# A change to a kernel

A Trainium2 kernel in Tile for eight cores. Each change is traced through the code before it is run; then its result is given, and at the end why.

## The inputs

From the reference program:

~~~python
D_MODEL = 1024
BATCH = 1
SEQ = 256
DEPTH = 2
GRID_W = 64
CTX_LEN = 256
ROPE_BASE = 10000.0
ROPE_DIM = 64
ROPE_FREQS = ROPE_DIM // 4
NORM_EPS = 1e-6
MASK_VALUE = -1e30
DIFF_HEADS = 4
DIFF_DIM = 64
DIFF_VDIM = 2 * DIFF_DIM
DIFF_QBLOCK = 128
HGRN_HEADS = 4
HGRN_DK = 128
HGRN_DV = 128
HGRN_CHUNK = 64
SWA_Q_HEADS = 8
SWA_KV_HEADS = 2
SWA_GROUP = SWA_Q_HEADS // SWA_KV_HEADS
SWA_DIM = 64
WINDOW = 128
SWA_BLOCK = 128
BRANCH_WIDTH = 512
N_BRANCHES = 3
D_FF = 4 * D_MODEL
SPLIT_SIZES = (DIFF_HEADS * 2 * DIFF_DIM, DIFF_HEADS * 2 * DIFF_DIM, DIFF_HEADS * DIFF_VDIM,
               HGRN_HEADS * HGRN_DK, HGRN_HEADS * HGRN_DK, HGRN_HEADS * HGRN_DK,
               HGRN_HEADS * HGRN_DV, HGRN_HEADS * HGRN_DV,
               SWA_Q_HEADS * SWA_DIM, SWA_KV_HEADS * SWA_DIM, SWA_KV_HEADS * SWA_DIM,
               N_BRANCHES * D_MODEL)
IN_WIDTH = sum(SPLIT_SIZES)
F32 = jnp.float32
kernel_name = "hybrid_diffattn_hgrn2_swa_dit"
def setup_float32(seed: int = 0) -> dict:
    key = jax.random.key(0)
    ks = jax.random.split(key, 17)
    def nrm(k, shape, scale):
        return jax.random.normal(k, shape, F32) * scale
    return {
        "x": nrm(ks[0], (BATCH, SEQ, D_MODEL), 1.0),
        "c": nrm(ks[1], (BATCH, D_MODEL), 1.0),
        "ctx": nrm(ks[2], (BATCH, CTX_LEN, D_MODEL), 1.0),
        "c_ctx": nrm(ks[3], (D_MODEL,), 1.0),
        "w_ada": nrm(ks[4], (DEPTH, D_MODEL, 6 * D_MODEL), 0.5 * D_MODEL ** -0.5),
        "b_ada": nrm(ks[5], (DEPTH, 6 * D_MODEL), 0.01),
        "norm_g": 1.0 + nrm(ks[6], (DEPTH, 4, D_MODEL), 0.02),
        "w_in": nrm(ks[7], (DEPTH, D_MODEL, IN_WIDTH), D_MODEL ** -0.5),
        "diff_lambda": nrm(ks[8], (DEPTH, 4, DIFF_DIM), 0.1),
        "diff_subln": 1.0 + nrm(ks[9], (DEPTH, DIFF_VDIM), 0.02),
        "hgrn_lb": nrm(ks[10], (DEPTH, 2, HGRN_HEADS * HGRN_DK), 0.1),
        "hgrn_norm": 1.0 + nrm(ks[11], (DEPTH, HGRN_DV), 0.02),
        "swa_sink": nrm(ks[12], (DEPTH, SWA_Q_HEADS), 0.5),
        "w_branch": nrm(ks[13], (DEPTH, N_BRANCHES, BRANCH_WIDTH, D_MODEL), BRANCH_WIDTH ** -0.5),
        "w_out": nrm(ks[14], (DEPTH, D_MODEL, D_MODEL), D_MODEL ** -0.5),
        "w_mlp_up": nrm(ks[15], (DEPTH, D_MODEL, D_FF), D_MODEL ** -0.5),
        "w_mlp_down": nrm(ks[16], (DEPTH, D_FF, D_MODEL), D_FF ** -0.5),
    }
def setup_float32(seed=0):
    import zlib
    import numpy as np
    out = dict(_drawn_inputs(seed))
    spreads = {}
    factors = {'norm_g': 3.203,
     'diff_lambda': 4.901,
     'diff_subln': 8.0,
     'hgrn_lb': 8.0,
     'hgrn_norm': 8.0,
     'swa_sink': 8.0}
    for name, (base, spread) in spreads.items():
        noise = np.random.default_rng([zlib.crc32(name.encode()), seed]).standard_normal(out[name].shape)
        drawn = base * np.exp(spread * noise) if base else spread * noise
        out[name] = __import__('jax').numpy.asarray(drawn.astype(out[name].dtype))
    for name, factor in factors.items():
        out[name] = (out[name] * factor).astype(out[name].dtype)
    return out
def setup_inputs():
    return {k: jnp.asarray(v).astype(jnp.bfloat16) for k, v in setup_float32(0).items()}
~~~

## The kernel

This version passes the check below. Parts that the changes do not touch are left out, as marked.

~~~python
import math
import numpy as np
import ml_dtypes
import concourse.bass as bass
import concourse.tile as tile
from concourse import mybir
BF = mybir.dt.bfloat16
F32 = mybir.dt.float32
F16 = mybir.dt.float16
U16 = mybir.dt.uint16
ACT = mybir.ActivationFunctionType
OP = mybir.AluOpType
# ... lines 13 to 17 left out
def _consts():
# ... lines 19 to 39 left out
    for m in (64, 32, 16, 8, 4):
# ... lines 41 to 45 left out
        masks.append((same & ~up_s & up_t).astype(np.float32))
# ... lines 47 to 50 left out
    mats.append(w)
    masks.append((same & (s <= t)).astype(np.float32))
# ... lines 53 to 62 left out
    for b_ in range(2):
        ind[idx, b_, 2 * (idx % 16) + b_] = 1.0
# ... lines 65 to 73 stand in the diff
    dr = pid % 2
    kvh = pid // 4
    pool = tc.alloc_tile_pool(name="main", bufs=1) if False else None
    with tc.sbuf_pool(name="w", bufs=1) as wp, tc.sbuf_pool(name="a", bufs=1) as ap, \
            tc.sbuf_pool(name="wk", bufs=2) as kp, tc.sbuf_pool(name="wq", bufs=4) as qp, tc.psum_pool(name="ps", bufs=8) as pp, \
            tc.manual_schedule(engines={mybir.EngineType.PE, mybir.EngineType.Activation, mybir.EngineType.DVE, mybir.EngineType.SP}):
        def ps(dt=F32):
            return pp.tile([128, 512], F32, name="ps", tag="b") if dt == F32 else pp.tile([128, 1024], BF, name="psb", tag="b")
        def bc(a, axis, n):
            a = a.unsqueeze(axis)
            shp = list(a.shape)
            shp[axis] = n
            return a.to_broadcast(shp)
        def dma(out, in_, gate=None):
            r = nc.sync.dma_start(out=out, in_=in_)
            if gate is not None:
                tc.add_manual_dep(r.ins, gate.ins.name, mybir.DependencyInfo(mybir.DependencyClass.Sync, mybir.DependencyReason.DATA), reason="prefetch window")
# ... lines 91 to 144 left out
        T.transpose(out=t1[:, 0:16], in_=prc[:], identity=ident[0:16, 0:16])
# ... lines 146 to 148 left out
        V.tensor_scalar(out=cc_[:], in0=t1[:, 0:16], scalar1=-80.0, scalar2=None, op0=OP.max)
        S.activation(out=ce[:], in_=cc_[:], func=ACT.Exp, scale=-1.0)
        V.tensor_scalar(out=ce[:], in0=ce[:], scalar1=1.0, scalar2=None, op0=OP.add)
        V.reciprocal(out=ct[:], in_=ce[:])
        cact = wp.tile([128, 8, 2], BF, name="cact")
        V.tensor_tensor(out=cact[:], in0=ct[:].rearrange("p (s k) -> p k s", s=2), in1=t1[:, 0:16].rearrange("p (s k) -> p k s", s=2), op=OP.mult)
        def ada_cols(ws):
            t = ps()
            for j, w in enumerate(ws):
                for k in range(8):
                    T.matmul(t[:, 2 * j:2 * j + 2], lhsT=w(k), rhs=cact[:, k, :], start=k == 0, stop=k == 7)
# ... lines 160 to 163 left out
        def exchange(pairs, **pat):
            with tc.collective(replica_groups=GROUPS, shared_outs=[o for o, _ in pairs], sems=len(pairs)) as cc:
                for (o, i), sem in zip(pairs, cc.sems):
# ... lines 167 to 172 stand in the diff
            exchange(pairs, rearrange=pat)
        def mod_tables(raw, l, ch, n, name):
# ... lines 175 to 177 left out
            last["mod"] = V.tensor_tensor(out=sh[:], in0=raw[:, 0:8, :], in1=bc(bT[:, o:o + 8], 2, 2), op=OP.add)
# ... lines 179 to 182 left out
        mods = {}
        last = {}
# ... lines 185 to 190 left out
        h0 = [ap.tile([128, 8, 256], BF, name=f"h0{q}", tag=f"hTa{q}") for q in range(2)]
# ... lines 192 to 238 left out
        T.transpose(out=t1[:, 0:96], in_=pr1[:], identity=ident[0:96, 0:96])
        T.transpose(out=t1[:, 128:192], in_=pr2[0:64, :], identity=ident[0:64, 0:64])
        V.tensor_copy(out=bT[:], in_=t1[:, 0:96])
        V.tensor_copy(out=gT[:, 0:64], in_=t1[:, 128:192])
        in_rstd(1)
        in_diag(1)
        mods[0, 0] = mod_tables(mAg[:].rearrange("p r (c s) -> p (r c) s", s=2), 0, 0, 0, "00")
# ... lines 246 to 254 left out
        def load_mlp(l, gate=None):
# ... lines 256 to 273 left out
        sink = wp.tile([128, 2], BF, name="sink")
# ... lines 275 to 286 left out
        for h in range(2):
            for q, nm in enumerate(("ctx", "x")):
                dma(out=xs[q * 64 + h * 32:q * 64 + h * 32 + 32, :], in_=ins[nm][0, bass.ds(pid * 32, 32), h * 512:(h + 1) * 512])
# ... lines 290 to 293 left out
        merge_w = {0: load_merge(0)}
        merge_w[0][2]((2,))
        mlp_w = {}
        sinkf = wp.tile([128, 2], F32, name="sinkf")
        lamp = ap.tile([128, 2, 2, 64], F32, name="lamp", tag="gr")
        lams = wp.tile([128, 4], F32, name="lams")
        lame = wp.tile([128, 4], F32, name="lame")
        sgn = wp.tile([128, 2], F32, name="sgn")
        lbd = wp.tile([128, 128], F32, name="lbd")
        lb1 = wp.tile([128, 128], F32, name="lb1")
        olb1 = wp.tile([128, 128], F32, name="olb1")
        ysc = wp.tile([128, 4], F32, name="ysc")
        def scalars():
            V.tensor_copy(out=sinkf[:], in_=sink[:])
            for l in range(2):
                V.tensor_tensor(out=lamp[:, l], in0=lamr[:, l, 0::2, :], in1=lamr[:, l, 1::2, :], op=OP.mult)
            V.tensor_reduce(out=lams[:], in_=lamp[:].rearrange("p l v d -> p (l v) d"), axis=AX.X, op=OP.add)
            S.activation(out=lame[:], in_=lams[:], func=ACT.Exp)
            yield
            for l in range(2):
                li = 0.8 - 0.6 * math.exp(-0.3 * l)
                V.tensor_tensor(out=sgn[:, l:l + 1], in0=lame[:, 2 * l + 1:2 * l + 2], in1=lame[:, 2 * l:2 * l + 1], op=OP.subtract)
                V.tensor_scalar(out=sgn[:, l:l + 1], in0=sgn[:, l:l + 1], scalar1=-li, scalar2=bw, op0=OP.add, op1=OP.mult)
                V.tensor_tensor(out=sgn[:, l:l + 1], in0=sgn[:, l:l + 1], in1=fw, op=OP.add)
            yield
        def bounds():
            V.tensor_tensor(out=lbd[:], in0=lbr[:, 1, :], in1=lbr[:, 0, :], op=OP.subtract)
            V.tensor_scalar(out=lbd[:], in0=lbd[:], scalar1=-80.0, scalar2=None, op0=OP.max)
            S.activation(out=lbd[:], in_=lbd[:], func=ACT.Exp, scale=-1.0)
            V.tensor_scalar(out=olb1[:], in0=lbd[:], scalar1=1.0, scalar2=None, op0=OP.add)
            V.reciprocal(out=lb1[:], in_=olb1[:])
            V.tensor_scalar(out=olb1[:], in0=lb1[:], scalar1=-1.0, scalar2=1.0, op0=OP.mult, op1=OP.add)
        def readout_scales():
            t = ps(BF)
            T.transpose(out=t[:, 0:68], in_=pr2[:], identity=ident[0:68, 0:68])
            V.tensor_copy(out=gT[:, 64:68], in_=t[:, 64:68])
            for l in range(2):
                li = 0.8 - 0.6 * math.exp(-0.3 * l)
                V.tensor_scalar(out=ysc[:, 2 * l:2 * l + 1], in0=gT[:, 64 + l:65 + l], scalar1=0.5 * (1.0 - li), scalar2=None, op0=OP.mult)
                V.tensor_scalar(out=ysc[:, 2 * l + 1:2 * l + 2], in0=gT[:, 66 + l:67 + l], scalar1=0.25, scalar2=None, op0=OP.mult)
        xr = ap.tile([128, 512], F32, name="xr")
        ROWS = {(0, 1): slice(0, 128), (0,): slice(0, 64), (1,): slice(64, 128)}
        def stats_of(sg):
            R = ROWS[sg]
            st = kp.tile([128, 4], F32, name=f"st{sg[-1]}")
            sq = ap.tile([128, 512], BF, name=f"sq{sg[0]}")
            S.activation(out=sq[R], in_=xr[R], func=ACT.Square, accum_out=st[R, 3:4])
            return st
        def residual(sg, y, g2, st, norm=True):
# ... lines 343 to 348 left out
            S.activation(out=sq, in_=y, func=ACT.Square, accum_out=st[R, 0:1])
# ... lines 350 to 352 left out
            T.matmul(t[:, 0:1], lhsT=pair(R), rhs=st[R, 0:1], start=True, stop=True)
# ... lines 354 to 372 left out
            def update():
                V.scalar_tensor_tensor(out=x, in0=w, scalar=r[:, 0:1], in1=x, op0=OP.mult, op1=OP.add)
# ... lines 375 to 394 left out
            def add(q, e):
                last["h"] = V.tensor_tensor(out=mine[q][:, 2 * e:2 * e + 2], in0=tmp[q][:, 2 * e:2 * e + 2], in1=pj(sh, e, q), op=OP.add)
# ... lines 397 to 410 left out
            last["ada"] = V.tensor_copy(out=m1[:], in_=ada_cols(tiles_of(wad1, 4) + tiles_of(wad2, 2))[:, 0:12])
# ... lines 412 to 420 left out
        def mod_rest(l, n):
# ... lines 422 to 425 left out
            gq = kp.tile([128, 8, ns], F32, name="gq_")
# ... lines 427 to 432 left out
            for kk in range(4):
                for si, q in enumerate(sg):
                    for h in range(2):
                        r0 = q * 64 + h * 32
                        T.matmul(t[r0:r0 + 32, kk * 128:kk * 128 + 128], lhsT=gb[:, h * 4 + kk, si, :], rhs=ident, start=True, stop=True)
# ... lines 438 to 441 left out
        def mod_cols(l, n):
            key = (l, 0 if n == 0 else 1)
            ch = 0 if n == 0 else 3
            o = (ch - 2 * (1 - l)) * 8
# ... lines 446 to 452 stand in the diff
        def mixer(l, hs, post):
            full = l == 0
            i0 = 0 if full else 2
            wT, wN = win[l]
            NQ = 4 - i0
            qs = (0, 1) if full else (1,)
            parts = [(0, 1)] if full else [(1,), (0,)]
            nq = NQ * 128
            Y = ap.tile([128, NQ, 384], BF, name="Y")
            Yrt = ap.tile([32 * len(qs), 8, 384], BF, name="Yrt", tag="Yr")
# ... lines 463 to 469 left out
            qh = ap.tile([128, 512], BF, name="qh")
            rawk = ap.tile([128, 512], BF, name="rawk")
            rawq = ap.tile([128, 512], BF, name="rawq")
            gs = ap.tile([128, 8, 3, NQ * 16], BF, name="gs", tag="gs")
            gr = ap.tile([128, 8, 3, NQ * 16], BF, name="gr", tag="gr")
            St = ap.tile([128, 4, 128], BF, name="St")
            qd = ap.tile([128, 512], BF, name="qd")
            kd = ap.tile([128, 512], BF, name="kd")
            zf = zc[:].rearrange("p i f -> p (i f)")
# ... lines 479 to 488 stand in the diff
                    o = (q - sg[0]) * 256
                    for k in range(8):
                        T.matmul(t[:, o:o + 256], lhsT=w[:, KC[k], c0:c0 + width], rhs=hs[q][:, k, :], start=k == 0, stop=k == 7)
                return t
            def z_proj(q):
                t = ps()
                for kk in range(8):
                    for i in range(2):
                        T.matmul(t[:, i * 128:(i + 1) * 128], lhsT=hs[q][:, kk, i * 128:i * 128 + 128], rhs=wN[:, KC[kk], 0:128], start=kk == 0 and i == 0, stop=kk == 7 and i == 1)
                return t
            def z_chain(sg):
                tz = {q: z_proj(q) for q in sg}
                for q in sg:
                    sl = half(q)
                    V.tensor_scalar(out=zf[:, sl], in0=tz[q][:, 0:256], scalar1=-20.0, scalar2=None, op0=OP.max)
                    S.activation(out=u[:, sl], in_=zf[:, sl], func=ACT.Exp, scale=-1.0)
                yield
                for q in sg:
                    sl = half(q)
                    S.activation(out=L1[:, sl], in_=u[:, sl], func=ACT.Ln, bias=1.0)
                    if full:
                        V.tensor_tensor(out=zf[:, sl], in0=zf[:, sl], in1=L1[:, sl], op=OP.add)
                        V.tensor_copy(out=nf[:, sl], in_=L1[:, sl])
                    else:
                        V.tensor_tensor(out=v3(u[:, sl]), in0=v3(u[:, sl]), in1=bc(lb1[:], 1, 2), op=OP.mult)
                        V.tensor_tensor(out=zf[:, sl], in0=zf[:, sl], in1=L1[:, sl], op=OP.add)
                yield
                for q in sg:
                    sl = half(q)
                    if full:
                        S.activation(out=kn[:, sl], in_=zf[:, sl], func=ACT.Exp, scale=-1.0)
                    else:
                        kr = ap.tile([128, 512], F32, name="kr")
                        S.activation(out=u[:, sl], in_=u[:, sl], func=ACT.Ln, bias=1.0)
# ... lines 523 to 529 stand in the diff
                o = sg[0] * 256
                n = len(sg) * 256
# ... lines 532 to 538 stand in the diff
                V.tensor_scalar(out=c_[:, 0:n], in0=t[:, 0:n], scalar1=-80.0, scalar2=None, op0=OP.max)
# ... lines 540 to 542 left out
            def hq_proj():
                t = projT(256, qs)
                tq = ap.tile([128, 512], F32, name="tq", tag="kr")
                if full:
                    S.activation(out=tq[:, 0:nq], in_=t[:, 0:nq], func=ACT.Tanh, scale=0.5)
                    V.scalar_tensor_tensor(out=qh[:, 0:nq], in0=tq[:, 0:nq], scalar=1.0, in1=t[:, 0:nq], op0=OP.add, op1=OP.mult)
                else:
                    c_ = sigmoid(t, nq, "q")
# ... lines 551 to 557 stand in the diff
                n = len(sg) * 256
                o = sg[0] * 256 if key == "k" or full else 0
                S.activation(out=raw[:, o:o + n], in_=t[:, 0:n], func=ACT.Copy, scale=scale)
                yield
                if 1 in sg:
                    lo = o + n - 256
                    t2 = ps()
                    T.matmul(t2[:, 0:256], lhsT=swapm, rhs=raw[:, lo:lo + 256], start=True, stop=True)
                    rs = kp.tile([128, 256], BF, name="rs")
                    rc = kp.tile([128, 256], BF, name="rc")
                    V.tensor_tensor(out=rc[:], in0=raw[:, lo:lo + 256], in1=cosT, op=OP.mult)
# ... lines 569 to 575 stand in the diff
                    t = ps()
                    i_ = [2 * q + e for q in sg for e in range(2)]
                    for kk in range(8):
                        for n_, i in enumerate(i_):
                            T.matmul(t[:, n_ * w:(n_ + 1) * w], lhsT=hs[i // 2][:, kk, (i % 2) * 128:(i % 2) * 128 + 128], rhs=wN[:, KC[kk], c0:c0 + w], start=kk == 0 and n_ == 0, stop=kk == 7 and i == i_[-1])
                        if kk == 3:
# ... lines 582 to 588 stand in the diff
                for n_ in range(NQ):
                    i = i0 + n_
                    for k in range(8):
                        T.matmul(t[:, n_ * 64:(n_ + 1) * 64], lhsT=hs[i // 2][:, k, i % 2::2], rhs=wN[:, KC[k], 448:512], start=k == 0, stop=k == 7)
                gt_ = ap.tile([128, 256], F32, name="gt_")
                m = nq // 2
                yo = Y[:, :, 320:384]
                f3 = lambda a: a.rearrange("p (i f) -> p i f", f=64)
                if full:
                    S.activation(out=gt_[:, 0:m], in_=t[:, 0:m], func=ACT.Tanh, scale=0.5)
                    V.scalar_tensor_tensor(out=yo, in0=f3(gt_[:, 0:m]), scalar=1.0, in1=f3(t[:, 0:m]), op0=OP.add, op1=OP.mult)
                else:
                    c_ = sigmoid(t, m, "g")
# ... lines 602 to 608 stand in the diff
                for q in qs:
                    o = (q - qs[0]) * 256
                    for k in range(8):
                        T.matmul(t[:, o:o + 256], lhsT=wT[:, KC[k], 384 + 128 * j:512 + 128 * j], rhs=hs[q][:, k, :], start=k == 0, stop=k == 7)
                    if q == 0:
                        yield
                go = gs[:, :, j, :].rearrange("p s (i t) -> p i s t", t=32)
                v4 = lambda a: a.rearrange("p (i s t) -> p i s t", s=8, t=32)
                if full:
                    last["proj"] = S.activation(out=go, in_=v4(t[:, 0:nq]), func=ACT.Tanh, scale=0.5)
                else:
                    c_ = sigmoid(t, nq, "m")
                    yield
                    last["proj"] = S.activation(out=go, in_=v4(c_[:, 0:nq]), func=ACT.Exp, scale=-1.0)
                yield
            def m_send():
# ... lines 625 to 631 stand in the diff
            def decay(w):
                t = ps()
                for n_ in range(NQ):
                    i = i0 + n_
                    T.matmul(t[:, n_ * 128:(n_ + 1) * 128], lhsT=nf[:, i * 128:(i + 1) * 128], rhs=cd[:, w, :], start=True, stop=True)
                return t
            def states():
                yield from need(("z", 0), ("z", 1), ("hv", 0), ("hv", 1))
                t = ps()
                T.matmul(t[:], lhsT=cd[:, 1, :], rhs=nf[:], start=True, stop=True)
                tt_ = ps()
                for i in range(4):
                    T.matmul(tt_[:, i:i + 1], lhsT=nf[:, i * 128:(i + 1) * 128], rhs=ones16[:], start=True, stop=True)
# ... lines 645 to 651 left out
                for i in range(4):
                    T.matmul(gk[:, i * 128:(i + 1) * 128], lhsT=kd[:, i * 128:(i + 1) * 128], rhs=Vt[:, i, 0:128], start=True, stop=True)
# ... lines 654 to 658 left out
                if full:
                    V.tensor_scalar(out=St[:, 0, :], in0=sg[:, 1, :], scalar1=bw, scalar2=None, op0=OP.mult)
                    V.tensor_scalar(out=St[:, 1, :], in0=sg[:, 0, :], scalar1=fw, scalar2=None, op0=OP.mult)
# ... lines 662 to 664 left out
                yield
# ... lines 666 to 672 stand in the diff
                t = decay(0)
# ... lines 674 to 680 stand in the diff
                t = decay(2 + lev)
                e = kp.tile([128, 512], BF, name="e")
                S.activation(out=e[:, 0:nq], in_=t[:, 0:nq], func=ACT.Exp)
                e2 = e
                if lev == 5:
                    e2 = ap.tile([128, 512], BF, name="e2")
                    S.activation(out=e2[:, 0:nq], in_=t[:, 0:nq], func=ACT.Exp, scale=-1.0)
                yield
                xq = kp.tile([128, 512], BF, name="xq")
                xk = kp.tile([128, 512], BF, name="xk")
                V.tensor_tensor(out=xq[:, 0:nq], in0=e[:, 0:nq], in1=qh[:, 0:nq], op=OP.mult)
                V.tensor_tensor(out=xk[:, 0:nq], in0=e2[:, 0:nq], in1=kq, op=OP.mult)
                yield
                g = ps()
                for n_ in range(NQ):
                    sl = slice(n_ * 128, (n_ + 1) * 128)
# ... lines 697 to 703 stand in the diff
                for e in range(2):
                    n_ = 2 * (q - qs[0]) + e
                    for c in range(2):
                        o0 = ((q - qs[0]) * 2 + c) * 128 + e
# ... lines 708 to 710 left out
                        T.matmul(oc, lhsT=Am[:, sl], rhs=Vt[:, ch, 0:128], start=True, stop=False)
                        T.matmul(oc, lhsT=qd[:, sl], rhs=St[:, ch, :], start=False, stop=True)
                n_ = 2 * (q - qs[0])
                last["y"] = S.activation(out=Y[:, n_:n_ + 2, 128:256], in_=t[:, 0:256].rearrange("p (i f) -> p i f", f=128), func=ACT.Copy, scale=0.5)
            def attn(n_, m):
                i = i0 + n_
                nk = 256 if i < 2 else 512
                ks = (0,) if i < 2 else (0, 1)
                yield from need(("q", i // 2), *[("k", q) for q in ks])
# ... lines 720 to 722 left out
                q0 = (n_ // 2) * 256 + i % 2
                T.matmul(t[:, 0:nk], lhsT=rawq[pr, q0:q0 + 255:2], rhs=rawk[pr, 0:nk], start=True, stop=not msk)
                if msk:
                    T.matmul(t[:, 256:512], lhsT=ident, rhs=tri[i % 2], start=False, stop=True)
                nm = qp.tile([128, 1], F32, name="nm")
                sm = qp.tile([128, 1], F32, name="sm")
                rc = qp.tile([128, 1], F32, name="rc_")
                yield
                if m == 0:
                    V.tensor_reduce(out=nm[:], in_=t[:, 0:nk], axis=AX.X, op=OP.max, negate=True)
                else:
                    mx = qp.tile([128, 1], F32, name="mx")
                    V.tensor_reduce(out=mx[:], in_=t[:, 0:nk], axis=AX.X, op=OP.max)
                    V.tensor_scalar(out=nm[:], in0=mx[:], scalar1=sinkf[:, l:l + 1], scalar2=-1.0, op0=OP.max, op1=OP.mult)
                yield
                pb = qp.tile([128, 512], BF, name="pb")
                S.activation(out=pb[:, 0:nk], in_=t[:, 0:nk], func=ACT.Exp, bias=nm[:], accum_out=sm[:])
                if m == 1:
                    se = qp.tile([128, 1], F32, name="se")
                    S.activation(out=se[:], in_=sinkf[:, l:l + 1], func=ACT.Exp, bias=nm[:])
                yield
                if m == 1:
                    V.tensor_tensor(out=sm[:], in0=sm[:], in1=se[:], op=OP.add)
                V.reciprocal(out=rc[:], in_=sm[:])
                if m == 0:
                    V.tensor_tensor(out=rc[:], in0=rc[:], in1=sgn[:, l:l + 1], op=OP.mult)
                tp = ps(BF)
                for kt in range(nk // 128):
                    T.transpose(out=tp[:, kt * 128:(kt + 1) * 128], in_=pb[:, kt * 128:(kt + 1) * 128], identity=ident)
# ... lines 752 to 754 left out
                yield from need(*[("dv" if m == 0 else "sv", q) for q in ks])
# ... lines 756 to 759 left out
                for kt in range(nk // 128):
                    T.matmul(o[:, 0:dv], lhsT=pT[:, kt * 128:(kt + 1) * 128], rhs=Vt[:, kt, vc:vc + dv], start=kt == 0, stop=kt == nk // 128 - 1)
# ... lines 762 to 821 stand in the diff
            idn = ident[0:nt, 0:nt]
            n4 = 4 * nt
            t = ps()
            for b in range(2):
                for h in range(4):
                    o = (b * 4 + h) * nt
                    for c in range(2):
                        T.matmul(t[:, o:o + nt], lhsT=Yr[:, 2 * h + c, b * 128:(b + 1) * 128], rhs=idn, start=c == 0, stop=c == 1)
            t2 = ps()
            for b in range(2):
                for h in range(4):
                    o = (b * 4 + h) * nt
                    for c in range(2):
                        T.matmul(t2[c * 64:(c + 1) * 64, o:o + nt], lhsT=Yr[:, 2 * h + c, 256 + 64 * b:320 + 64 * b], rhs=idn, start=True, stop=True)
# ... lines 836 to 844 left out
            for v in range(2):
                T.matmul(ssq[v][:, 0:n4], lhsT=ones[:], rhs=sq[:, hv_[v]], start=True, stop=True)
# ... lines 847 to 850 left out
            gv = gr[:].rearrange("p r j t -> p (r j) t")
            mg = {j: ap.tile([128, 512], BF, name=f"mg{j}", tag=("kn", "nhi", "qd")[j]) for j in range(3)}
            def branch(j, c0, c1):
                z = ps()
                for ct in range(c0, c1):
                    for k in range(4):
                        T.matmul(z[:, ct * nt:(ct + 1) * nt], lhsT=wb[:, 4 * j + k, ct * 128:(ct + 1) * 128], rhs=yT[:, 4 * j + k, :], start=k == 0, stop=k == 3)
# ... lines 858 to 862 left out
            def acc(a, b_, c0, c1):
                sl = slice(c0 * nt, c1 * nt)
                V.tensor_tensor(out=mg[a][:, sl], in0=mg[a][:, sl], in1=mg[b_][:, sl], op=OP.add)
            yield
            z2 = branch(2, 0, 8)
            V.scalar_tensor_tensor(out=yv[:, 0:n4], in0=t[:, 0:n4], scalar=ysc[:, 2 * l:2 * l + 1], in1=rs_[:, 0:n4], op0=OP.mult, op1=OP.mult)
            V.tensor_tensor(out=gtmp[:, 0:n4], in0=rs_[:, n4:2 * n4], in1=t2[:, n4:2 * n4], op=OP.mult)
            V.scalar_tensor_tensor(out=yv[:, n4:2 * n4], in0=t[:, n4:2 * n4], scalar=ysc[:, 2 * l + 1:2 * l + 2], in1=gtmp[:, 0:n4], op0=OP.mult, op1=OP.mult)
# ... lines 871 to 878 left out
            for v, z in enumerate(zs):
                gated(1, z, 4 * v, 4 * v + 4)
                acc(1, 0, 4 * v, 4 * v + 4)
                for k in range(4 * v, 4 * v + 4):
                    for si, q in enumerate(sg):
                        for h in range(2):
                            r0 = q * 64 + h * 32
                            T.matmul(y[r0:r0 + 32, :], lhsT=mg[1][:, k * nt + si * 32:k * nt + si * 32 + 32], rhs=wo[:, k, h * 512:(h + 1) * 512], start=k == 0, stop=k == 7)
            yield y
        def mlp(l, q, h):
# ... lines 889 to 891 left out
            for kk in range(8):
                for f in range(4):
                    T.matmul(tu[f // 2][:, (f % 2) * 256:(f % 2) * 256 + 256], lhsT=up[:, KC[kk], f * 128:(f + 1) * 128], rhs=h[:, kk, :], start=kk == 0 and f % 2 == 0, stop=kk == 7 and f % 2 == 1)
# ... lines 895 to 902 left out
            snd = ap.tile([128, 2, 2, 512], BF, name=f"snd{q}", tag=f"snd{q}")
            for h_ in range(2):
                for b in range(2):
                    t = ps()
                    for f in range(4):
                        T.matmul(t[:], lhsT=at[:, f, b::2], rhs=dn[:, f, h_ * 512:(h_ + 1) * 512], start=f == 0, stop=f == 3)
                    if b == 0:
                        V.tensor_copy(out=snd[:, h_, b, :], in_=t[:])
                    else:
                        last["snd"] = S.activation(out=snd[:, h_, b, :], in_=t[:], func=ACT.Copy)
# ... lines 913 to 921 stand in the diff
                    r0 = q * 64 + h_ * 32
                    T.matmul(y[r0:r0 + 32, :], lhsT=eb[:, b, :], rhs=rec[:, h_, b, :], start=b == 0, stop=b == 1)
# ... lines 924 to 932 stand in the diff
            if l == 0:
                G.tensor_copy(out=xr[:], in_=xs[:])
            st = stats_of(sg)
# ... lines 936 to 942 stand in the diff
            if l == 0:
                load_win(1, 2, win[1], gate=last["h"])
# ... lines 945 to 968 stand in the diff
            else:
                yield from run(residual((q,), o[-1], G2[l, 1], st, norm=False), o)
                xb = o[-1][0]
                fin = wp.tile([64, 8, 512], BF, name="fin", tag="wT")
                gather([(fin[h_ * 32:h_ * 32 + 32], xb[64 + h_ * 32:64 + h_ * 32 + 32, :]) for h_ in range(2)])
                for h_, e in ((0, nc.sync), (1, nc.scalar)):
                    e.dma_start(out=outs[0][0, :, h_ * 512:(h_ + 1) * 512].rearrange("(r t) f -> t r f", t=32), in_=fin[h_ * 32:h_ * 32 + 32, :, :])
            yield
        def aux():
            readout_scales()
            yield
            yield from mod_rest(0, 0)
            mod_cols(0, 2)
            yield
            yield from mod_rest(0, 2)
            mod_cols(1, 0)
            yield
            bounds()
            yield
# ... lines 988 to 1002 stand in the diff
~~~

## The check

Each version is built for the chip and then run in the instruction-level simulator with its race detector on. The run must end, and the outputs must be finite and agree with the reference within bounds. A version can fail by a data race, a semaphore race, a deadlock, NaN or inf, wrong values, a read of memory that it has not written, or a refusal by the build. The simulator fills memory that was never written with NaN and refuses most reads of bytes that still belong to an earlier tile. Tile gives a tile its slot at its first write; tiles of one tag take their slots in the order in which the code first writes them, while other ready work may be reordered; a deadlock over slots is found when the kernel is built.

## Change 1, to the kernel above

~~~diff
--- before.py
+++ after.py
@@ -65,9 +65,53 @@
     ind = ind.reshape(P, 64)
     b = lambda a: np.ascontiguousarray(a).astype(ml_dtypes.bfloat16)
     return b(cbf), np.ascontiguousarray(cdir).astype(np.float16), np.ascontiguousarray(cf), np.ascontiguousarray(fl), b(ind)
+BLOCK = object()
+class Clock:
+    def __init__(self):
+        self.free = {"PE": 0.0, "ACT": 0.0, "DVE": 0.0, "POOL": 0.0}
+        self.t = 0.0
+        self.end = 0.0
+        self.pe_end = 0.0
+    def op(self, eng, cost):
+        ready = self.t if eng == "PE" else max(self.t, self.pe_end)
+        start = max(self.free[eng], ready)
+        self.free[eng] = start + cost
+        end = start + cost + 0.15
+        self.end = max(self.end, end)
+        if eng == "PE":
+            self.pe_end = max(self.pe_end, end)
+    def step(self, g):
+        self.end, self.pe_end = self.t, 0.0
+        v = next(g)
+        self.t = max(self.t, self.end)
+        return v
+class Meter:
+    def __init__(self, eng, clock, name):
+        self._e, self._c, self._n = eng, clock, name
+    def __getattr__(self, nm):
+        f = getattr(self._e, nm)
+        def call(*a, **k):
+            out = k.get("out", a[0] if a else None)
+            if out is not None and hasattr(out, "shape"):
+                n = 1
+                for d in list(out.shape)[1:]:
+                    n *= d
+                wide = any(getattr(x, "dtype", None) == F32 for x in list(a) + list(k.values()))
+                if self._n == "PE":
+                    f32 = getattr(k.get("rhs"), "dtype", None) == F32
+                    c = max(n, 56) * 0.0005 * (4 if f32 else 1) * (0.5 if out.shape[0] <= 64 else 1)
+                elif self._n == "ACT":
+                    c = 0.1 + 0.00083 * n + (0.093 if "accum_out" in k else 0) + (1.3 if nm == "preload_act_table_set" else 0)
+                else:
+                    c = 0.07 + n * (0.00105 if wide else 0.0005)
+                self._c.op(self._n, c)
+            return f(*a, **k)
+        return call
 def kernel(tc, ins, outs):
     nc = tc.nc
-    V, S, G, T = nc.vector, nc.scalar, nc.gpsimd, nc.tensor
+    G = nc.gpsimd
+    clock = Clock()
+    V, S, T = Meter(nc.vector, clock, "DVE"), Meter(nc.scalar, clock, "ACT"), Meter(nc.tensor, clock, "PE")
     cbf_d, cdir_d, cf_d, fl_d, ind_d = [nc.inline_tensor(a, name=n) for a, n in zip(_consts(), ("cbf", "cdir", "cff", "cfl", "cind"))]
     pid = nc.sync.partition_id()
     hd = pid // 2
@@ -167,6 +211,8 @@
                     cc.remote_dma_broadcast_einops(o, i, remote_sem=sem, **pat)
                 for (o, i), sem in zip(pairs, cc.sems):
                     cc.wait_inc(sem, 16, acquire=[o])
+            nb = sum(math.prod(list(o.shape)) * (4 if o.dtype == F32 else 2) for o, _ in pairs)
+            clock.free["POOL"] = clock.end = max(clock.free["POOL"], clock.t, clock.end) + 1.6 + nb / 360e3
         def gather(pairs, pat="R p f -> S p R f"):
             exchange(pairs, repeat=pat)
         def alltoall(pairs, pat):
@@ -446,7 +492,9 @@
             mods[key] = mod_tables(adar[l][:, o:o + 16, :], l, ch, n, f"{l}{n}")
         Am = ap.tile([128, 512], BF, name="Am")
         G.memset(Am[:], 0.0)
-        active = []
+        streams = []
+        def spawn(g, prio, delay=0.0):
+            streams.append([max(clock.t, clock.end) + delay, prio, g, False])
         def chain(*gens):
             for g in gens:
                 yield from g
@@ -479,10 +527,13 @@
             v3 = lambda a: a.rearrange("p (i f) -> p i f", i=2)
             half = lambda q: slice(q * 256, q * 256 + 256)
             kq = kTt[:, i0 * 128:512]
-            done = set()
+            done = {}
+            def mark(k):
+                done[k] = max(clock.t, clock.end)
             def need(*keys):
                 while not all(k in done for k in keys):
-                    yield
+                    yield BLOCK
+                clock.t = max([clock.t] + [done[k] for k in keys])
             def projT(c0, sg, w=wT, width=128):
                 t = ps()
                 for q in sg:
@@ -523,7 +574,7 @@
                         S.activation(out=kr[:, sl], in_=zf[:, sl], func=ACT.Exp, scale=-1.0)
                         V.tensor_tensor(out=nf[:, sl], in0=L1[:, sl], in1=u[:, sl], op=OP.subtract)
                         V.tensor_tensor(out=v3(kn[:, sl]), in0=v3(kr[:, sl]), in1=bc(olb1[:], 1, 2), op=OP.mult)
-                    done.add(("z", q))
+                    mark(("z", q))
                 yield
             def kn_T(sg):
                 t = ps(BF)
@@ -532,7 +583,7 @@
                 for i in range(n // 128):
                     T.transpose(out=t[:, i * 128:(i + 1) * 128], in_=kn[:, o + i * 128:o + (i + 1) * 128], identity=ident)
                 V.tensor_copy(out=kTt[:, o:o + n], in_=t[:, 0:n])
-                done.add("kT")
+                mark("kT")
                 yield
             def sigmoid(t, n, nm):
                 c_ = kp.tile([128, 256], F32, name="sgc")
@@ -551,7 +602,7 @@
                     yield
                     S.activation(out=tq[:, 0:nq], in_=c_[:, 0:nq], func=ACT.Exp, scale=-1.0)
                     V.scalar_tensor_tensor(out=qh[:, 0:nq], in0=tq[:, 0:nq], scalar=2.0, in1=t[:, 0:nq], op0=OP.mult, op1=OP.mult)
-                done.add("qh")
+                mark("qh")
                 yield
             def rotary(raw, c0, sg, scale, key):
                 t = projT(c0, sg)
@@ -569,7 +620,7 @@
                     V.tensor_tensor(out=rs[:], in0=t2[:, 0:256], in1=sinT, op=OP.mult)
                     V.tensor_tensor(out=raw[:, lo:lo + 256], in0=rc[:], in1=rs[:], op=OP.add)
                 for q in sg:
-                    done.add((key, q))
+                    mark((key, q))
                 yield
             def values(sg, which=("hv", "dv", "sv")):
                 for c0, w, nm in ((128, 128, "hv"), (256, 128, "dv"), (384, 64, "sv")):
@@ -582,7 +633,7 @@
                             yield
                     S.activation(out=Vt[:, i_[0]:i_[-1] + 1, c0 - 128:c0 - 128 + w], in_=t[:, 0:len(i_) * w].rearrange("p (i f) -> p i f", f=w), func=ACT.Copy)
                     for q in sg:
-                        done.add((nm, q))
+                        mark((nm, q))
                     yield
             def g_gate():
                 t = ps()
@@ -602,7 +653,7 @@
                     yield
                     S.activation(out=gt_[:, 0:m], in_=c_[:, 0:m], func=ACT.Exp, scale=-1.0)
                     V.scalar_tensor_tensor(out=yo, in0=f3(gt_[:, 0:m]), scalar=2.0, in1=f3(t[:, 0:m]), op0=OP.mult, op1=OP.mult)
-                done.add("g")
+                mark("g")
                 yield
             def m_gate(j):
                 t = ps()
@@ -625,7 +676,7 @@
                 alltoall([(gr[:].rearrange("p r j t -> p r (j t)"), gs[:].rearrange("p s j t -> p (s j t)"))], "R p (S f) -> S p R f")
                 if full:
                     yield from ada_rest()
-                    merge_w[0][2]((0, 1, 3, 4), gate=last["ada"])
+                    merge_w[0][2]((0, 1), gate=last["ada"])
                 else:
                     merge_w[1][2]((4,), gate=last["proj"])
                 yield
@@ -666,7 +717,7 @@
                 V.scalar_tensor_tensor(out=sc[:], in0=sg[:, 1, :], scalar=al[:, 0:1], in1=sc[:], op0=OP.mult, op1=OP.add)
                 V.scalar_tensor_tensor(out=St[:, 2, :], in0=sc[:], scalar=al[:, 3:4], in1=s2[:, 0, :], op0=OP.mult, op1=OP.add)
                 V.scalar_tensor_tensor(out=St[:, 3, :], in0=sc[:], scalar=al[:, 2:3], in1=s2[:, 1, :], op0=OP.mult, op1=OP.add)
-                done.add("St")
+                mark("St")
                 yield
             def qdecay():
                 yield from need(("z", 1), "qh")
@@ -674,7 +725,7 @@
                 S.activation(out=qd[:, 0:nq], in_=t[:, 0:nq], func=ACT.Exp)
                 yield
                 V.tensor_tensor(out=qd[:, 0:nq], in0=qd[:, 0:nq], in1=qh[:, 0:nq], op=OP.mult)
-                done.add("qd")
+                mark("qd")
                 yield
             def level(lev):
                 yield from need(("z", 1), "qh", "kT")
@@ -697,7 +748,7 @@
                     T.matmul(g[:, sl], lhsT=xk[:, sl], rhs=xq[:, sl], start=True, stop=True)
                 yield
                 V.copy_predicated(out=Am[:, 0:nq].rearrange("p (i f) -> p i f", f=128), mask=bc(cd[:, 8 + lev, :].bitcast(U16), 1, NQ), data=g[:, 0:nq].rearrange("p (i f) -> p i f", f=128))
-                done.add(("lev", lev))
+                mark(("lev", lev))
                 yield
             def hgrn_out(q):
                 t = ps()
@@ -762,60 +813,61 @@
                 yield
                 yc = 0 if m == 0 else 256
                 S.activation(out=Y[:, n_, yc:yc + dv], in_=o[:, 0:dv], func=ACT.Copy, scale=rc[:])
-                done.add(("a", n_, m))
+                mark(("a", n_, m))
                 yield
             def finish():
                 yield from need("g", "St", "qd", *[("lev", v) for v in range(6)], *[("a", n_, m) for n_ in range(NQ) for m in range(2)])
                 for q in reversed(qs):
                     hgrn_out(q)
                 alltoall([(Yrt[32 * (q - qs[0]):32 * (q - qs[0]) + 32], Y[:, 2 * (q - qs[0]):2 * (q - qs[0]) + 2, :]) for q in reversed(qs)], "R (S t) b f -> S (t b) R f")
-                active.insert(0, post(l, qs, Yrt, gr))
+                spawn(post(l, qs, Yrt, gr), 0)
                 if not full:
                     mlp_w[1] = load_mlp(1, gate=last["y"])
                 else:
-                    active.append(aux())
+                    spawn(aux(), 1)
                     S.preload_act_table_set(NAT)
+                    merge_w[0][2]((3, 4), gate=last["y"])
                     mlp_w[0] = load_mlp(0, gate=last["y"])
                     win[1] = load_win(1, 0)
                     load_win(1, 1, win[1])
                 yield
             at_ = [attn(n_, m) for n_ in reversed(range(NQ)) for m in range(2)]
+            def wait_seg(q):
+                while q not in hs:
+                    yield BLOCK
+                clock.t = max(clock.t, hs["t", q])
             if full:
-                for _ in z_chain((0, 1)):
-                    pass
-                for g in (hq_proj(), ):
-                    for _ in g:
-                        pass
-                gk_, gq_ = rotary(rawk, 128, (0, 1), 1.0, "k"), rotary(rawq, 0, (0, 1), 0.125, "q")
-                next(gk_)
-                for _ in kn_T((0, 1)):
-                    pass
-                next(gq_)
-                next(gk_)
-                next(gq_)
-                for _ in scalars():
-                    pass
-                return [
-                    chain(values((0, 1))), chain(m_gate(0), m_gate(1), m_gate(2), m_send(), g_gate()),
-                    chain(level(0), level(3)), chain(states(), level(1), level(4)), chain(level(2), level(5), qdecay()),
-                    chain(*at_[0::4]), chain(*at_[1::4]), chain(*at_[2::4]), chain(*at_[3::4]), finish()]
-            def seg_need(q):
-                while q not in hs:
-                    yield
-            def lat_side():
-                yield from seg_need(1)
-                yield from chain(z_chain((1,)))
-                yield from chain(kn_T((1,)))
-                yield from values((1,))
-            def lat_proj():
-                yield from seg_need(1)
-                yield
-                yield from chain(hq_proj(), rotary(rawk, 128, (1,), 1.0, "k"), rotary(rawq, 0, (1,), 0.125, "q"), m_gate(0), m_gate(1), m_gate(2), m_send(), g_gate())
-            def ctx_side():
-                yield from seg_need(0)
-                yield from chain(z_chain((0,)), rotary(rawk, 128, (0,), 1.0, "k"), values((0,)))
-            return [lat_side(), lat_proj(), ctx_side(), chain(level(0), level(2), level(4), qdecay()), chain(level(1), level(3), level(5)), states(),
-                    *at_, finish()]
+                at0 = lambda t, g, p: streams.append([t, p, g, False])
+                at0(13.0, z_chain((0, 1)), 0)
+                at0(14.0, hq_proj(), 1)
+                at0(14.5, chain(need(("z", 0), ("z", 1)), kn_T((0, 1))), 0)
+                at0(15.0, rotary(rawk, 128, (0, 1), 1.0, "k"), 1)
+                at0(16.0, rotary(rawq, 0, (0, 1), 0.125, "q"), 1)
+                at0(19.0, values((0, 1)), 3)
+                at0(23.0, chain(m_gate(0), m_gate(1), m_gate(2), m_send()), 5)
+                at0(24.0, g_gate(), 6)
+                at0(23.0, scalars(), 5)
+                for i, gs_ in enumerate(((level(0), level(3)), (states(), level(1), level(4)), (level(2), level(5), qdecay()))):
+                    at0(17.0, chain(*gs_), 1)
+                for i in range(4):
+                    at0(17.0, chain(*at_[i::4]), 2)
+                at0(30.0, finish(), 0)
+                return
+            on = lambda q, *g: chain(wait_seg(q), *g)
+            spawn(on(1, z_chain((1,)), kn_T((1,))), 0)
+            spawn(on(1, hq_proj()), 1)
+            spawn(on(1, rotary(rawk, 128, (1,), 1.0, "k"), rotary(rawq, 0, (1,), 0.125, "q"), values((1,))), 2)
+            spawn(on(1, m_gate(0), m_gate(1), m_gate(2), m_send()), 5)
+            spawn(on(1, g_gate()), 6)
+            spawn(on(0, z_chain((0,))), 0)
+            spawn(on(0, rotary(rawk, 128, (0,), 1.0, "k"), values((0,))), 0)
+            spawn(chain(level(0), level(3)), 3)
+            spawn(chain(level(1), level(4), qdecay()), 3)
+            spawn(chain(level(2), level(5)), 3)
+            spawn(states(), 1)
+            for g in at_:
+                spawn(g, 1)
+            spawn(finish(), 0)
         def merge(l, sg, Yr, gr):
             wb, wo, _ = merge_w[l]
             nt = 32 * len(sg)
@@ -913,9 +965,7 @@
                     if not (h_ == 1 and b == 1):
                         yield
             alltoall([(rec[:, h_], snd[:, h_]) for h_ in range(2)], "R (S t) b f -> S (R t) b f")
-            flags.add((l, "snd"))
-            for _ in range(3):
-                yield
+            yield
             y = ps()
             for h_ in range(2):
                 for b in range(2):
@@ -924,9 +974,9 @@
             yield y
         def run(g, out, stop=False):
             for v in g:
-                if v is not None:
+                if v is not None and v is not BLOCK:
                     out.append(v)
-                yield
+                yield v if v is BLOCK else None
         h1 = {}
         flags = set()
         def post(l, sg, Yr, gr):
@@ -936,7 +986,7 @@
             o = []
             yield from run(merge(l, sg, Yr, gr), o)
             while (l, 0) not in G2 or (l, 1) not in mods:
-                yield
+                yield BLOCK
             yield from run(residual(sg, o[-1], G2[l, 0], st), o)
             xb, r2, update = o[-1]
             h = exchange_h(sg, xb, r2, mods[l, 1], "hTb")
@@ -945,24 +995,23 @@
                 load_win(1, 3, win[1], gate=last["h"])
             update()
             for q in reversed(sg):
-                active.insert(1 - q, post2(l, q, h[q], stats_of((q,))))
+                spawn(post2(l, q, h[q], stats_of((q,))), 0 if q == 1 else 1, 0.0 if q == 1 else 2.0)
             yield
         def post2(l, q, h, st):
-            while q == 0 and (l, "snd") not in flags:
-                yield
             o = []
             yield from run(mlp(l, q, h), o, stop=True)
             while (l, 1) not in G2:
-                yield
+                yield BLOCK
             if l == 0:
                 while (1, 0) not in mods:
-                    yield
+                    yield BLOCK
                 yield from run(residual((q,), o[-1], G2[l, 1], st), o)
                 xb, r2, update = o[-1]
                 h1.update(exchange_h((q,), xb, r2, mods[1, 0], "hTa"))
+                h1["t", q] = clock.end
                 if q == 1:
                     update()
-                    active.extend(mixer(1, h1, post))
+                    mixer(1, h1, post)
                 else:
                     merge_w[1] = load_merge(1)
                     merge_w[1][2]((2, 0, 1, 3), gate=last["h"])
@@ -988,15 +1037,22 @@
             yield from mod_rest(1, 0)
             mod_cols(1, 2)
             yield from mod_rest(1, 2)
-        def drive(stop=None):
-            n = 0
-            while active and not (stop and stop()):
-                n += 1
-                assert n < 3000
-                for g in list(active):
-                    try:
-                        next(g)
-                    except StopIteration:
-                        active.remove(g)
-        active += mixer(0, {0: h0[0][:], 1: h0[1][:]}, post)
-        drive()
+        clock.free.update(PE=13.0, ACT=14.0, DVE=14.0, POOL=10.0)
+        mixer(0, {0: h0[0][:], 1: h0[1][:]}, post)
+        while streams:
+            runnable = [e for e in streams if not e[3]]
+            assert runnable
+            now = clock.free["PE"]
+            e = min(runnable, key=lambda e: (max(e[0], now), e[1], e[0]))
+            clock.t = e[0]
+            try:
+                e[3] = clock.step(e[2]) is BLOCK
+                e[0] = clock.t
+                ended = False
+            except StopIteration:
+                streams.remove(e)
+                ended = True
+            if not e[3] or ended:
+                for o in streams:
+                    if o is not e:
+                        o[3] = False
~~~

### Trace

1. Hunks in order.
 - New `Clock` and `Meter`; `V, S, T` become metered wrappers. No buffer changes, but `clock` now decides issue order.
 - `exchange` adds a POOL cost; Python only.
 - `active` becomes `streams` with `spawn(g, prio, delay)`.
 - `done` becomes a dict; `need` yields `BLOCK` and raises `clock.t`; `done.add` becomes `mark` throughout.
 - `m_send` gates merge parts `(0, 1)` only; `finish` loads `(3, 4)` with `gate=last["y"]`.
 - `mixer`, l = 0: z, hq, kn_T, rotary and `scalars()` were run to the end or stepped by hand; now they are streams with a start time and priority. l = 1: `lat_proj` is split into several streams. Touched: `sgc`, `e`, `xq`, `xk` (2 slots each), the `wq` tags (4), PSUM tag `b` (8 banks), `sinkf`, `sgn`.
 - `post`, `post2`, `run`: `BLOCK` is passed through; the `snd` wait is dropped.
 - The driver picks the minimum of `(max(e[0], now), prio, e[0])`, with `now = clock.free["PE"]`.

2. `Meter.__getattr__` takes `k.get("out", a[0])`, counts free elements, and calls `f(*a, **k)` unchanged. Matmuls pass the output positionally, activations by `out=`. Operands reach the engines as before. `dma` uses `nc.sync` directly. No operand becomes illegal here.

3. Merge split: does `(3, 4)` still load before use? `finish` calls it after `spawn(post(...))`, but spawning runs no step of `post`. The loader is called within the same `next()` of `finish`, so it is traced before any `merge` step. `last["y"]` is set by `hgrn_out` a few lines earlier. That closes it.

4. `run` passes `BLOCK` and does not append it to `out`, so `o[-1]` remains the yielded tile or tuple. `level` reaches the driver through `chain` with `yield from`, and `values` and `states` through it or directly, so `BLOCK` passes there too. The producers of z, qh, kT, q, k, hv, dv, sv and St all call `mark` after their writes. A keyed consumer is therefore traced after its producer.

5. Which l = 0 orders rested on the removed straight-line code rather than on a key? The old block ended with `for _ in scalars(): pass` before returning the attention streams. `scalars` writes `sinkf` and `sgn`. The printed first writer of `sinkf` is `V.tensor_copy(out=sinkf[:], in_=sink[:])`; `sgn` is written in its second step. The readers are in `attn`: `scalar1=sinkf[:, l:l + 1]` in step 2 for m = 1, and `in1=sgn[:, l:l + 1]` for m = 0. The only opening wait of `attn` is `need(("q", i // 2), *[("k", q) for q in ks])`. No key names the scalars.
 The starts are `at0(23.0, scalars(), 5)` against `at0(17.0, chain(*at_[i::4]), 2)`. Does the clock nevertheless put the scalars first? The driver must be run by hand.

6. Start: PE = 13, ACT = DVE = 14.
 - z_chain (13.0) is the minimum. `z_proj` for two q is 32 matmuls at 128 × 0.0005 = 0.064, so PE = 15.05. Its next ready time is about 16.03.
 - now 15.05: kn_T (prio 0) blocks. hq_proj (prio 1, 14.0) runs 16 × 0.128 = 2.05, so PE = 17.10; qh is marked about 18.0.
 - now 17.10: z_chain's second step uses ACT and DVE only, ready about 19.36. Then rotary k (15.0, prio 1) goes before levels (17.0): PE = 19.14.
 - now 19.14: rotary q (16.0, prio 1): PE = 21.19.
 - now 21.19: z_chain step 3 marks both z keys, about 22.64. kn_T then passes `need` with `clock.t` = 22.64; four transposes give PE = 22.90 and kT is marked about 23.5.

7. now 22.90 onward: scalars has start 23.0 but priority 5.
 - z_chain and hq_proj end. Levels 0 and 2 (e[0] = 17.0, prio 1) pass their keys, and rotary k and q take their second steps, marking k and q at about 24.3 and 25.3. All are priority 1 and ready at now. PE comes to about 24.2.
 - `states` blocks on hv. The attention streams (e[0] = 17.0, prio 2) come next. values (19.0, prio 3), m_gate (23.0, prio 5, earlier in the list) and scalars are all behind them.

8. Attention, first trips. The first stream is `attn(3, 0)`: the keys exist, `clock.t` becomes about 25.3, a 512-column matmul and, if `msk` holds here, a 256-column mask cost up to 0.384, PE about 25.7. The second is `attn(3, 1)`: step 1 moves PE to about 26.1, ready about 26.2. The third and fourth, `attn(2, 0)` and `attn(2, 1)`, still have e[0] = 17.0 and precede it; PE is about 26.8. Priority-1 level steps may fall between and only advance PE.
 Now `attn(3, 0)` at 25.8 and `attn(3, 1)` at 26.2 are both ready at 26.8 with priority 2. They are chosen before values (3) and scalars (5). Step 2 of `attn(3, 1)` issues `V.tensor_scalar(... scalar1=sinkf[:, l:l + 1] ...)`. No step of `scalars` has run.

9. Could small errors in these costs reverse it? The comparison is time first, then priority. For `scalars` to win, every attention and level stream must be unready at `now`, values must have run, and m_gate, tied at 23.0 and priority 5 and earlier in `streams`, must have run too. values is ready from 19.0, and one half-step of it costs 32 × 0.064 / 2, about 1.02. The attention's matmul-to-ready delay is only 0.15. Running values once therefore makes `attn(3, 1)` ready again before `scalars`. The margin is large. Left-out lines 720 to 722 sit after the printed `need` and cannot move the scalars stream ahead.

10. The effect: `sinkf = wp.tile(...)` gets its slot at the first write, and that write is traced after the read. A dependency tracker working in traced order sees no writer before this read, so nothing makes it wait. In-order VectorE issue also puts the read ahead of the copy, since both are on DVE. The bytes have not been written under that name.

11. `sgn`: the m = 0 reader is in step 4, two steps later. Whether `scalars` has taken both steps by then is doubtful, but it adds only a second instance.

12. Two-slot tags: at l = 1 levels have priority 3 and attention 1. Three level streams can write `e` before the first is read. The third `e` then waits on ACT for a DVE read that may be queued behind an attention reciprocal, itself waiting for an exp queued behind that `e`. This cycle needs a particular interleaving; it is possible, not shown. `sgc` can similarly have three users, with hq finishing early.

13. PSUM: l = 0 may hold four attention banks, level outputs, values and m_gate; the exact peak depends on left-out lines of `states`. The total cannot be formed.

14. Weighing: the read of `sinkf` ahead of its first write follows from the selection rule with a wide margin and comes early in layer 0. The slot cycle at l = 1 is later and only possible. The forecast is a read of memory never written, met in the first m = 1 attention block.

Verdict before the run: it reads memory that it has not written, or goes out of bounds (chance of passing: 8 in 100).

### Result

The version read memory that it had not written, or went out of bounds.

~~~text
concourse.bass_interp.WorkerFailure: Worker process crashed during simulation: 1 (exit code 1), 2 (exit code 1), 3 (exit code 1), 4 (exit code 1), 5 (exit code 1), 6 (exit code 1), 7 (exit code 1), 8 (exit code 1)
Worker 1 raised RuntimeError: Attempt to read data for sbuf tensor sinkf_310 (id: 51) accessed memory that's uninitialized
(The other workers' errors are in this exception's `raised`, and on stderr.)
~~~

## Trying a fix

Step 10 of the trace found this fault: the message's `sinkf` is the tile that an m = 1 `attn` block reads before `scalars` has written it, and worker 1 stops on the uninitialized bytes. Its suffix 310 and id 51 name the tile only. The `sgn` of step 11 needs the same order.

~~~diff
--- before.py
+++ after.py
@@ -847,5 +847,4 @@
                 at0(23.0, chain(m_gate(0), m_gate(1), m_gate(2), m_send()), 5)
                 at0(24.0, g_gate(), 6)
-                at0(23.0, scalars(), 5)
                 for i, gs_ in enumerate(((level(0), level(3)), (states(), level(1), level(4)), (level(2), level(5), qdecay()))):
                     at0(17.0, chain(*gs_), 1)
@@ -1038,4 +1037,6 @@
             mod_cols(1, 2)
             yield from mod_rest(1, 2)
+        for _ in scalars():
+            pass
         clock.free.update(PE=13.0, ACT=14.0, DVE=14.0, POOL=10.0)
         mixer(0, {0: h0[0][:], 1: h0[1][:]}, post)
~~~

Both steps of `scalars` are now traced before any stream exists, so `sinkf` and `sgn` have writers before every reader, and `lamp` takes tag `gr` before the tile `gr`. The clock values are set afterwards, so the other streams keep nearly their old order, for which the build found no deadlock. A later unkeyed reader, such as one of `ysc`, `lb1` or `gr`, or a race in layer 1, may still have been hidden. Chance of passing: 66 in 100.

The patched version passed the check.

The run confirms that tracing `scalars` first removes the read of unwritten `sinkf`; the patched version was not run on a chip. This cures the fault with a real dependency, but gives up `scalars` as a stream and queues it before layer 0's z steps, which do not need it. "The clock values are set afterwards" holds for `clock.free` alone; `clock.end` is not set there, but `clock.step` resets it before each step, so it does not shift the streams. The order of `gr` in `post` after `m_send` still rests on no key.

## Why change 1 failed

`need` covers only marked keys, as the code shows, and Tile draws dependencies from traced order; start times and priorities choose that order here, but hold no reader behind its writer. Before the change `for _ in scalars(): pass` ran before any attention stream was returned, and that protected the readers.

A chip would be harmed too (not run): the Trainium skill's TensorE page calls the VectorE queue strict FIFO, so the read would precede the copy and take leftover bytes; the size of the error depends on them.

The trace in hindsight. The forecast was right, by the true cause. Steps 5 and 8 decided it: no key, and priority 2 before 5.

Step 7 is false at "marking k and q at about 24.3 and 25.3". Levels 0 and 2, at 17.0, precede the rotary steps, so with two-byte rotary tables (their lines are left out) k comes at about 25.2 and q at about 25.9. Step 8's "`clock.t` becomes about 25.3" is therefore about 25.9, and its PE "about 25.7" about 26.3, if the mask matmul applies to `attn(3, 0)` (the line that sets `msk` is left out). Step 7's PE "about 24.2" is nearer 24.3, and the later times of step 8 slip too: `attn(3, 1)` is ready at about 26.7 (26.85 with that mask matmul in `attn(3, 0)`), not 26.2. The order holds.

Step 6's "both z keys, about 22.64" fits only q = 1; q = 0 is about 22.33.

Step 5's readers omit the `se` activation. Step 5 also missed a second lost order: `g_gate` used to follow `m_send` in one chain, so the key `"g"` in `finish` implied that the gates had been sent; now the two are separate streams and it does not. The patched version passed without a key there, so in its order this did no harm.

Step 11's `sgn` doubt is not settled by the message; the patch traces both writes first. Step 12's cycle did not occur in the patched version, which leaves the layer 1 lines as they were. Step 13 rested on left-out lines; the patched version built without a deadlock over slots.

To carry over. When setup that ran to completion becomes a prioritised stream, list every tile it writes and check that each reader waits on a key set after that write, or that the write is still traced first; start times and priorities are not such a wait.
